# A change to a kernel

A Trainium2 kernel in raw Bass. Each change is traced through the code before it is run; then its result is given, and at the end why.

## The inputs

From the reference program:

~~~python
D_MODEL = 1024
BATCH = 1
SEQ = 256
DEPTH = 2
N_META = 16
D_RNN = D_MODEL
LRU_HEADS = 16
LRU_HEAD_DIM = D_RNN // LRU_HEADS
CONV_A = 4
LRU_C = 8.0
D_CONV = D_MODEL
CONV_B = 3
N_GROUPS = 4
EXPERTS_PER_GROUP = 8
N_EXPERTS = N_GROUPS * EXPERTS_PER_GROUP
TOP_K = 2
D_EXPERT = D_MODEL // 2
BLK = 128
N_MIXERS = 2
N_A_LAYERS = (DEPTH + 1) // 2
N_B_LAYERS = DEPTH // 2
ALPHA = (2.0 * DEPTH) ** 0.25
BETA = (8.0 * DEPTH) ** -0.25
LN_EPS = 1e-5
SSM_GROUP = 16
N_GROUPS_2 = D_MODEL // SSM_GROUP
SSM_STATE = 64
DT_MIN = 1e-3
DT_MAX = 1e-1
N_HEADS = 8
QK_NOPE = 128
QK_ROPE = 64
V_HEAD = 128
Q_LORA = 384
KV_LORA = 256
ROPE_THETA = 10000.0
Q_BLOCK = 128
SM_SCALE = (QK_NOPE + QK_ROPE) ** -0.5
NEG_INF = -1e30
D_FF = 4 * D_MODEL
N_A_LAYERS_2 = DEPTH // 2
N_B_LAYERS_2 = DEPTH - N_A_LAYERS_2
DN_ALPHA = (2 * DEPTH) ** 0.25
DN_BETA = (8 * DEPTH) ** -0.25
RMS_EPS = 1e-6
_drawn_inputs = setup_inputs
def setup_inputs(seed=0):
    out = dict(first_inputs(seed))
    for name, value in second_inputs(seed + 1).items():
        if name != "x":
            out[name + "_2"] = value
    return out
def setup_inputs(seed=0):
    import zlib
    import numpy as np
    out = dict(_drawn_inputs(seed))
    spreads = {}
    factors = {'lru_conv_b': 3.752,
     'lru_b_a': 8.0,
     'lru_b_i': 8.0,
     'moe_b_group': 8.0,
     'moe_b_expert': 7.02,
     'ssm_lam_re_2': 64.0,
     'ssm_lam_im_2': 45.768,
     'ssm_log_dt_2': 46.848,
     'ssm_b_re_2': 63.936,
     'ssm_b_im_2': 64.0,
     'ssm_c_re_2': 64.0,
     'ssm_c_im_2': 64.0,
     'kv_norm_g_2': 8.0,
     'q_norm_g_2': 8.0}
    for name, (base, spread) in spreads.items():
        noise = np.random.default_rng([zlib.crc32(name.encode()), seed]).standard_normal(out[name].shape)
        drawn = base * np.exp(spread * noise) if base else spread * noise
        out[name] = __import__('jax').numpy.asarray(drawn.astype(out[name].dtype))
    for name, factor in factors.items():
        out[name] = (out[name] * factor).astype(out[name].dtype)
    return out
~~~

## The kernel

This version passes the check below. Parts that the changes do not touch are left out, as marked.

~~~python
from contextlib import ExitStack
import math
import numpy as np
import concourse.bass as bass
from concourse import mybir
F32 = mybir.dt.float32
I32 = mybir.dt.int32
U32 = mybir.dt.uint32
ALU = mybir.AluOpType
ACT = mybir.ActivationFunctionType
AX = mybir.AxisListType
P = 128
D = 1024
DC = D // P
NMETA = 16
# ... lines 16 to 21 left out
NG, EPG = 4, 8
NE = NG * EPG
DE = D // 2
CAP = 32
ROUND_ROWS = NE * CAP
MAX_ROUNDS = -(-T // CAP)
# ... lines 28 to 34 left out
HEADS, NOPE, ROPE, VH = 8, 128, 64, 128
QL, KVL = 384, 256
SM_SCALE = (NOPE + ROPE) ** -0.5
# ... lines 38 to 45 left out
def first_and_second_block(nc, a, out):
    xs_dram = nc.dram_tensor("expert_rows_in", [MAX_ROUNDS * ROUND_ROWS, D], F32).ap()
    ys_dram = nc.dram_tensor("expert_rows_out", [MAX_ROUNDS * ROUND_ROWS, D], F32).ap()
    rot_dram = nc.dram_tensor("s5_rotations", [4, P, SLOT], F32).ap()
    ctx = ExitStack()
    with ctx:
        def sb(name, shape, dt=F32):
            return ctx.enter_context(nc.sbuf_tensor(name, shape, dt))
        ln_blocks = {"mix0": [0, 1, 2], "ffn0": [0, 1, 2], "mix1": [1, 2], "ffn1": [1, 2],
                     "s5": [1, 2], "mlp0": [1, 2], "mla": [1, 2], "mlp1": [1, 2]}
        ln_order = list(ln_blocks)
        shared, base = {}, {}
        def share(kind, counts):
            total = 0
            for name, n in counts:
                shared[name], base[name] = kind, total
                total += n
        for kind in ("var", "sd", "normed"):
            share(kind, [(f"{n}_{kind}", len(b)) for n, b in ln_blocks.items()])
        for kind in ("turned", "hT"):
            share(kind, [(f"x_{kind}", 6)] + [(f"{n}_{kind}", 2 * len(b)) for n, b in ln_blocks.items()])
        share("mixed", [(f"{n}_mixed", len(b)) for n, b in ln_blocks.items() if not n.startswith("ffn")])
        share("piece", [(f"{n}_piece", 7 if n.startswith("mlp") else 1) for n in ln_blocks if not n.startswith("ffn")])
# ... lines 69 to 80 stand in the diff
                                                 "maps_ready", "angles")])
        share("act_constants", [("lam_exp", 1), ("p_dt", 1), ("p_tanh", 1), ("p_sin", 4), ("s5_ncre", 1), ("a_tab", 3),
                                ("latent_rms", 2), ("ckvT", 1), ("cqT_a", 2), ("cqT", 1)])
        share("pe_constants", [("par_turned", 1), ("s5_coef_turned", 1), ("s5_bb_turned", 1), ("ckv_turned", 1),
                               ("cq_turned", 1), ("qr_turned", 2), ("kr_turned", 1)])
        share("evacuated", [("lru_evac", 16), ("sc_cg_out", 8), ("s5_g", 8), ("glu_sig", 8)])
        share("left_ready", [("lru_z", 8), ("sc_z", 8), ("s5_y", 8), ("glu_done", 8), ("oT", 8)])
        share("gated", [("lru_conv", 8), ("sc_gated", 8), ("s5_rotated", ST)])
        share("projected", [("lru_proj", 16), ("sc_cg", 8), ("glu_proj", 8)])
        share("projected_2", [("lru_gated", 8), ("sc_v", 8), ("s5_bu", ST), ("scores", 2 * HEADS)])
        share("projected_3", [("sc_bg", 8), ("s5_summed", ST), ("weighed", HEADS)])
        sems = {}
        def S(name):
            name = shared.get(name, name)
            if name not in sems:
                sems[name] = nc.alloc_semaphore(name)
            return sems[name]
        def nth(name, count):
            return S(name), base.get(name, 0) + count
# ... lines 100 to 104 left out
        rowb = sb("rowb", [P, D])
# ... lines 106 to 108 left out
        before = sb("before", [P, P])
        par = sb("par", [P, DC, 12])
        w_route = sb("w_route", [P, 2, DC, NG + NE])
        b_route = sb("b_route", [1, 2, NG + NE])
        iota_e = sb("iota_e", [P, NE])
# ... lines 114 to 119 left out
        gates = sb("gates", [P, 3, 2])
# ... lines 121 to 126 left out
        tmps = [tmp_a[:, :], multi[:, 2048:3072]]
        gain_bc, bias_bc = multi[:, 0:1024], multi[:, 1024:2048]
        xs_in = [multi[:, 256 * b:256 * b + 256] for b in range(2)]
        xT = [multi[:, 512 + 256 * b:768 + 256 * b].rearrange("p (k s) -> p k s", k=DC) for b in range(2)]
# ... lines 131 to 133 left out
        y_out = [multi[:, 1792 + 256 * b:2048 + 256 * b] for b in range(2)]
# ... lines 135 to 143 left out
        for i, (n, c0) in enumerate((("lru_x0", D), ("lru_x1", D + 512), ("lru_y0", 0), ("lru_y1", 512))):
            add(n, cols(lw, c0, 512), ("lru_proj", 4 * i + 4))
        def add_rows(prefix, w, pieces, stage, blocks):
            for j in range(pieces):
                over = (f"{stage}_mixed", blocks) if j == pieces - 1 else (f"{stage}_piece", j + 1)
# ... lines 149 to 164 left out
        def add_mlp(layer):
            for j in range(8):
                add(f"ff1_{layer}_{j}", cols(a["w_ff1_2"][layer], 512 * j, 512), (f"ff_proj{layer}", 4 * j + 4))
            add_rows(f"ff2_{layer}_", a["w_ff2_2"][layer], 8, f"mlp{layer}", 2)
        add_mlp(0)
        add("kv_a", cols(a["kv_w_a_2"], 0, KVL + ROPE), ("latent", 2))
# ... lines 171 to 181 left out
        for name, _, over in plan:
            if name.startswith("experts"):
# ... lines 184 to 193 left out
                turns = [t + NE // 2 for t in turns]
                for b in range(2):
                    for kind, s in order[b]:
                        holder[s] = (("down" if kind == "down" else "gate_up") + name[-1], NE - 1 + b)
# ... lines 198 to 203 left out
        def slot_wait(eng, name):
            eng.wait_ge(loaded[place[name]], 16 * (turn[name] + 1))
        def slot_view(name, k, n):
            return ring[:, place[name], 0:k * n].rearrange("p (k n) -> p k n", k=k)
        def region(start, *shape):
            n = 1
            for x in shape:
                n *= x
            v = work[:, start:start + n]
            if len(shape) == 2:
                return v.rearrange("p (a b) -> p a b", a=shape[0])
            if len(shape) == 3:
                return v.rearrange("p (a b c) -> p a b c", a=shape[0], b=shape[1])
            return v
# ... lines 218 to 228 left out
        sc_cv = [region(520 + 260 * b, TC) for b in range(2)]
        sc_a = region(1040, SEQ)
        sc_z = region(1300, DC, SEQ)
        early_rows = [region(1024 * i, 1024) for i in range(2)]
# ... lines 233 to 238 stand in the diff
        s5_t2 = region(10260, 1024)
        rot_k = region(10260, 4, SEQ)
        iota_t = region(11284, SEQ)
        s5_y = region(0, DC, SEQ)
# ... lines 243 to 248 left out
        s5_q1 = [t[:, 512 * b:512 * b + 512].rearrange("p (a n) -> p a n", a=2)
                 for t in (work[:, 9216:10240], rowb) for b in range(2)]
# ... lines 251 to 260 left out
        ckv = region(9472, 2, KVL + ROPE)
        cq = region(10112, 2, QL)
        ckvT = region(10880, KVL // P, SEQ)
        cqT = region(11392, QL // P, SEQ)
        cos_t = region(12160, 2, ROPE // 2)
        sin_t = region(12224, 2, ROPE // 2)
        ang = region(12288, 2, ROPE // 2)
# ... lines 268 to 274 stand in the diff
        rope_u = region(14656, 512)
        pos_i = sb("pos_i", [P, 2], I32)
        pos_f = sb("pos_f", [P, 2])
        inv_f = region(15168, ROPE // 2)
        g_kv = region(15200, KVL)
        g_q = region(15456, QL)
        qr_rot_b = [qr_rot, qr_in]
        kr2 = region(15840, 2, 2, ROPE)
# ... lines 283 to 296 left out
        def _(sp):
            def slot_free(when):
                if when:
                    sp.wait_ge(*nth(when[0], when[1]))
            def load_experts(l, name):
                order, before_ = expert_at[name]
                w = {"gate": a["moe_w_gate"][l], "up": a["moe_w_up"][l], "down": a["moe_w_down"][l]}
                def load_pair(e, step, first):
                    for b in range(2):
                        for kind, s in order[b]:
                            src = w[kind][e + b]
                            if kind == "down":
                                src = src.rearrange("(q p) n -> p q n", p=P)
                                dst = ring[:, s, :].rearrange("p (q n) -> p q n", q=4)
                            else:
                                src = src.rearrange("(p k) n -> p (k n)", k=DC)
                                dst = ring[:, s, :]
                            if first:
                                slot_free(free_when[name][s])
                            else:
                                sp.wait_ge(*nth(("down" if kind == "down" else "gate_up") + str(l), step * 2 + (b - 1)))
                            sp.dma_start(dst, src).then_inc(loaded[s], 16)
                load_pair(0, 0, True)
                with sp.Fori(1, NE // 2) as step:
                    load_pair(step * 2, step, False)
                sp.wait_ge(*nth(f"rounds_known{l}", 1))
                rounds = sp.value_load(rounds_i[0:1, l:l + 1], min_val=1, max_val=MAX_ROUNDS)
                with sp.If(rounds > 1):
                    sp.wait_ge(*nth(f"down{l}", NE))
                    with sp.Fori(1, rounds) as r:
                        with sp.Fori(0, NE) as e:
                            n = (r - 1) * NE + e
                            sp.wait_ge(*nth(f"more_ready{l}", n + 1))
                            for kind, s in (("gate", 0), ("up", 1), ("down", 2)):
                                src = w[kind][e]
                                if kind == "down":
                                    src = src.rearrange("(q p) n -> p q n", p=P)
                                    dst = ring[:, s, :].rearrange("p (q n) -> p q n", q=4)
                                else:
                                    src = src.rearrange("(p k) n -> p (k n)", k=DC)
                                    dst = ring[:, s, :]
                                sp.dma_start(dst, src).then_inc(S(f"more_loaded{l}"), 16)
                        sp.wait_ge(*nth(f"more_used{l}", r * NE))
                        sp.sem_inc(S("more_rounds"), 1)
                sp.end_ifs()
            for b, (t0, n) in enumerate(BLOCKS):
                src = a["meta_tokens"] if b == 0 else a["x"][0, t0 - NMETA:t0 - NMETA + n, :]
                sp.dma_start(hres[0:n, b, :], src).then_inc(S(f"x_loaded{b}"), 16)
# ... lines 345 to 347 left out
            for src, n in vec:
                sp.dma_start(rowb[r:r + n, :], src).then_inc(S("vectors_loaded"), 16)
                r += n
            for i, w in enumerate((a["lru_w_a"][0], a["lru_w_i"][0])):
                for j in range(2):
# ... lines 353 to 365 stand in the diff
                    for b in range(2):
                        sp.wait_ge(*nth(f"rot_stored{b}", 16 * (int(name[-1]) + 1)))
                n = 1
                for x in src.shape[1:]:
                    n *= x
                dst = ring[:, s, 0:n]
                if len(src.shape) == 3:
                    dst = dst.rearrange("p (k n) -> p k n", k=src.shape[1])
                sp.dma_start(dst, src).then_inc(loaded[s], 16)
            for b in (1, 2):
                sp.wait_ge(*nth("mlp1_normed", b))
                t0 = BLOCKS[b][0] - NMETA
                sp.dma_start(out[0, t0:t0 + P, :], hres[:, b, :]).then_inc(S("stored"), 16)
            sp.wait_ge(*nth("stored", 32))
        @block.gpsimd
        def _(pool):
            step = [0]
            def link(ins):
                step[0] += 1
                ins.then_inc(S("pool_step"), 1)
                pool.wait_ge(*nth("pool_step", step[0]))
# ... lines 387 to 389 left out
            for l in range(2):
                pool.dma_start(w_route[:, l, :, 0:NG],
                               a["moe_w_group"][l].rearrange("(p k) n -> p k n", k=DC)).then_inc(S("route_loaded"), 16)
                pool.dma_start(w_route[:, l, :, NG:NG + NE],
                               a["moe_w_expert"][l].rearrange("(p k) n -> p k n", k=DC)).then_inc(S("route_loaded"), 16)
                pool.dma_start(b_route[0:1, l, 0:NG], a["moe_b_group"][l:l + 1, :]).then_inc(S("route_loaded"), 16)
                pool.dma_start(b_route[0:1, l, NG:NG + NE],
# ... lines 397 to 402 left out
            nc.gpsimd.iota(iota_e[:, :], pattern=[[1, NE]], base=0, channel_multiplier=0,
                           allow_small_or_imprecise_dtypes=True).then_inc(S("consts"), 1)
            nc.gpsimd.iota(marks[:, :], pattern=[[CAP, MAX_ROUNDS - 1]], base=CAP, channel_multiplier=0,
                           allow_small_or_imprecise_dtypes=True).then_inc(S("consts"), 1)
            nc.gpsimd.iota(int_p[:, 0:1], pattern=[[0, 1]], base=0, channel_multiplier=1).then_inc(S("consts"), 1)
            def broadcast_rows(n):
                g, b = ln_rows[n]
                i = ln_order.index(n)
                if i > 0:
                    prev = ln_order[i - 1]
                    pool.wait_ge(*nth(f"{prev}_normed", len(ln_blocks[prev])))
                rows_at = (gain_bc, bias_bc)
                if n.startswith("ffn"):
                    rows_at = early_rows
                else:
                    for dst, src in ((gain_bc, g), (bias_bc, b)):
                        pool.dma_start(dst[0:1, :], src).then_inc(S("rows_loaded"), 16)
                pool.wait_ge(*nth("rows_loaded", 32 * (i + 1)))
                for dst, src in zip((gain_bc, bias_bc), rows_at):
                    nc.gpsimd.partition_broadcast(dst, src[0:1, :], P).then_inc(S("rows_ready"), 1)
            def rows_of(dram, r0, n):
                return dram[bass.ds(r0, n), :]
            def load_s5():
                for i, src in enumerate((a["ssm_lam_re_2"][0], a["ssm_lam_im_2"][0])):
                    pool.dma_start(pre[0:SG, i, :], src).then_inc(S("s5_loaded"), 16)
                pool.dma_start(pre[0:SG, 2, 0:1], a["ssm_log_dt_2"][0].rearrange("(g o) -> g o", o=1)).then_inc(S("s5_loaded"), 16)
                for dst, src in ((s5_br, a["ssm_b_re_2"][0]), (s5_bi, a["ssm_b_im_2"][0])):
                    pool.dma_start(dst[0:SS, :].rearrange("p (g c) -> p g c", c=SC),
                                   src.rearrange("g p c -> p g c")).then_inc(S("s5_loaded"), 16)
                for i, src in enumerate((a["ssm_c_re_2"][0], a["ssm_c_im_2"][0])):
                    pool.dma_start(s5_c[:, i], src.rearrange("(m q) c p -> (q c) m p", q=8)).then_inc(S("s5_loaded"), 16)
                nc.gpsimd.iota(iota_t, pattern=[[1, SEQ]], base=0, channel_multiplier=0,
                               allow_small_or_imprecise_dtypes=True).then_inc(S("iota_t"), 1)
            def moe(l):
                blocks = ln_blocks[f"ffn{l}"]
                nb = len(blocks)
                def scatter(signal):
                    for i, b in enumerate(blocks):
                        n = BLOCKS[b][1]
                        for k in range(2):
                            pool.indirect_dma_start(
                                out=xs_dram, out_offset=bass.IndirectOffsetOnAxis(ap=slots_u[0:n, i, k:k + 1], axis=0),
# ... lines 445 to 448 left out
                scatter(f"scattered{l}")
                if l == 0:
                    load_s5()
                for dst, src in zip(early_rows, ln_rows[f"ffn{l}"]):
                    pool.dma_start(dst[0:1, :], src).then_inc(S("rows_loaded"), 16)
# ... lines 454 to 467 stand in the diff
                    pool.wait_ge(*nth(f"more_zero{l}", 1))
                    with pool.Fori(1, rounds) as r:
                        for c in range(ROUND_ROWS // P):
                            pool.dma_start(rows_of(xs_dram, r * ROUND_ROWS + c * P, P), rowb[:, :])\
                                .then_inc(S(f"more_zeroed{l}"), 16)
                        pool.wait_ge(*nth(f"more_zeroed{l}", r * (16 * (ROUND_ROWS // P))))
                    with pool.Fori(1, MAX_ROUNDS) as r:
                        for c in range(ROUND_ROWS // P):
                            pool.dma_start(rows_of(ys_dram, r * ROUND_ROWS + c * P, P), rowb[:, :])\
                                .then_inc(S(f"more_cleared{l}"), 16)
                        pool.wait_ge(*nth(f"more_cleared{l}", r * (16 * (ROUND_ROWS // P))))
                    scatter(f"more_scattered{l}")
                    pool.wait_ge(*nth(f"more_scattered{l}", 32 * nb))
                    with pool.Fori(1, rounds) as r:
# ... lines 482 to 515 stand in the diff
            for c in range(ROUND_ROWS // P):
                pool.dma_start(xs_dram[P * c:P * c + P, :], rowb[:, :]).then_inc(S("rows_zeroed"), 16)
            moe(0)
            broadcast_rows("mix1")
            for g in range(8):
# ... lines 521 to 524 left out
            broadcast_rows("s5")
# ... lines 526 to 545 left out
            broadcast_rows("mlp0")
            broadcast_rows("mla")
# ... lines 548 to 551 left out
            for dst, src, n in ((inv_f, a["inv_freq"], ROPE // 2), (g_kv, a["kv_norm_g_2"], KVL), (g_q, a["q_norm_g_2"][0], QL)):
                pool.dma_start(dst[0:1, :], src.rearrange("(o n) -> o n", o=1)).then_inc(S("attn_rows"), 16)
            pool.wait_ge(*nth("attn_rows", 48))
            for dst in (inv_f, g_kv, g_q):
                nc.gpsimd.partition_broadcast(dst, dst[0:1, :], P).then_inc(S("attn_bc"), 1)
# ... lines 557 to 563 stand in the diff
                    for h in range(2):
                        j = 2 * i + h
                        if j >= 2:
                            pe.wait_ge(*nth(f"{n}_hT", j - 1))
                        for c in range(4):
                            mm = pe.transpose(ps[:, j % 2, c * P:c * P + m], hres[0:m, b, (4 * h + c) * P:(4 * h + c + 1) * P],
                                              ident[0:m, 0:m])
                        mm.then_inc(S(f"{n}_turned"), 1)
            def project(name, c, bank, t0, n, sem_):
                w = slot_view(name, DC, 512)
                for k in range(DC):
                    mm = pe.matmul(ps[:, bank, 0:n], w[:, k, P * c:P * c + P], hT[:, k, t0:t0 + n],
                                   start=(k == 0), stop=(k == DC - 1))
                mm.then_inc(S(sem_), 1)
            def rows_out(n, blocks, pieces, left, t_off):
# ... lines 579 to 589 left out
                for p_ in range(last - 1):
                    slot_wait(pe, pieces[p_])
                    for b in blocks:
                        mm = piece(p_, b)
                    mm.then_inc(S(f"{n}_piece"), 1)
                for b in blocks:
                    slot_wait(pe, pieces[last - 1])
                    mm = piece(last - 1, b)
                    if b == blocks[-1]:
# ... lines 599 to 605 stand in the diff
                        mm = pe.matmul(ps[32 * q:32 * q + 32, bank, 0:256].rearrange("p (u n) -> p u n", u=2),
                                       x[:, k, :], gu[:, k, :, P * q:P * q + P], start=(k == 0), stop=(k == DC - 1))
                return mm
            def down(hT_, bank, s):
                w = ring[:, s, :].rearrange("p (k n) -> p k n", k=4)
                for k in range(4):
                    for q in range(4):
                        mm = pe.matmul(ps[32 * q:32 * q + 32, bank, 0:256], hT_[:, 32 * k:32 * k + 32],
                                       w[:, k, 256 * q:256 * q + 256], start=(k == 0), stop=(k == 3))
                return mm
            def s5_constants(k):
# ... lines 617 to 621 left out
                if k == 5:
                    pe.wait_ge(*nth("s5_bb", 1))
                    for i, src in enumerate((s5_t0, s5_t1)):
                        for h in range(2):
                            for c in range(4):
                                mm = pe.transpose(ps[:, (0, 1, 6, 7)[2 * i + h], 256 + SS * c:256 + SS * c + SS],
                                                  src[0:SS, P * (4 * h + c):P * (4 * h + c + 1)], ident[0:SS, 0:SS])
# ... lines 629 to 635 left out
            def moe(l):
                blocks = ln_blocks[f"ffn{l}"]
                transposes(f"mix{l}", blocks, f"mix{l}_normed")
                pe.wait_ge(*nth(f"mix{l}_hT", 2 * len(blocks)))
# ... lines 640 to 642 left out
                for i, b in enumerate(blocks):
# ... lines 644 to 647 left out
                    mm = pe.matmul(ps[:, 7, 36 * i:36 * i + 36], ones[0:1, :], b_route[0:1, l, :],
                                   start=False, stop=(i == len(blocks) - 1), skip_group_check=True)
                mm.then_inc(S(f"logits{l}"), 1)
                pe.wait_ge(*nth(f"choice{l}", 1))
                nb = len(blocks)
                o = rowb[:, 800:800 + 32 * nb].rearrange("p (b e) -> p b e", b=nb)
# ... lines 654 to 661 left out
                order, turns0 = expert_at[f"experts{l}"]
                def expert(n, st, b, first=False):
                    o_ = dict(order[b])
                    g, d_ = o_["gate"], o_["down"]
                    pe.wait_ge(*nth(f"xs_loaded{l}_{b}", (st + 1) * 16))
                    for h in range(2):
                        mm = pe.transpose(ps[:, b, P * h:P * h + P], xs_in[b][:, P * h:P * h + P], ident[:, :])
                    mm.then_inc(S(f"xs_turned{l}"), 1)
# ... lines 670 to 676 stand in the diff
                    pe.wait_ge(*nth(f"hidT_ready{l}", n + 1))
                    pe.wait_ge(loaded[d_], (st + (turns0[d_] + 1)) * 16)
                    if not first:
                        pe.wait_ge(*nth(f"y_ready{l}", n - 1))
# ... lines 681 to 689 left out
                with pe.Fori(PREP_STEPS if l == 0 else 1, NE // 2) as i:
# ... lines 691 to 693 left out
                with pe.If(rounds > 1):
                    pe.wait_ge(*nth(f"y_ready{l}", NE))
                    with pe.Fori(1, rounds) as r:
                        with pe.Fori(0, NE) as e:
                            n = (r - 1) * NE + e
                            pe.wait_ge(*nth(f"more_xs{l}", (n + 1) * 16))
                            for h in range(2):
                                mm = pe.transpose(ps[:, 0, P * h:P * h + P], xs_in[0][:, P * h:P * h + P], ident[:, :])
# ... lines 702 to 708 stand in the diff
                            down(hidT[0], 4, 2).then_inc(S(f"more_used{l}"), 1)
                pe.end_ifs()
            pe.wait_ge(*nth("ident", 1))
            transposes("x", [0, 1, 2], None)
            pe.wait_ge(*nth("vectors_loaded", 16 * 7))
            for c in range(DC):
                mm = pe.transpose(ps[:, 7, 12 * c:12 * c + 12], rowb[0:12, P * c:P * c + P], ident[0:12, 0:12])
# ... lines 716 to 747 left out
            for m in range(DC):
                for i, kind in enumerate(("cg", "v", "bg")):
                    j = 3 * m + i
                    name = f"sc_{kind}{m // 4}"
# ... lines 752 to 755 left out
                    bank = 2 + 3 * (m % 2) + i
                    t0, n = (t_first, TC) if kind != "bg" else (NMETA, SEQ)
                    project(name, m % 4, bank, t0, n, f"sc_{kind}")
# ... lines 759 to 801 left out
            for m in range(DC):
                for i, kind in enumerate("vg"):
                    name = f"glu_{kind}{m // 4}"
# ... lines 805 to 815 left out
            def mlp(layer, before_):
                transposes(before_, [1, 2], f"{before_}_normed")
                pe.wait_ge(*nth(f"{before_}_hT", 4))
                for c in range(DFF // P):
                    name = f"ff1_{layer}_{c // 4}"
                    if c % 4 == 0:
                        slot_wait(pe, name)
                    if c >= 4:
                        pe.wait_ge(*nth(f"ff_relu{layer}", c - 3))
                    project(name, c % 4, 2 + c % 4, NMETA, SEQ, f"ff_proj{layer}")
                pe.wait_ge(*nth(f"ff_sq{layer}", DFF // P))
                rows_out(f"mlp{layer}", [1, 2], [f"ff2_{layer}_{j}" for j in range(8)], ff, NMETA)
# ... lines 828 to 830 left out
            for name, n, bank in (("kv_a", KVL + ROPE, 2), ("q_a", QL, 4)):
                slot_wait(pe, name)
                w = slot_view(name, DC, n)
                for b in range(2):
                    for k in range(DC):
                        mm = pe.matmul(ps[:, bank + b, 0:n], hT[:, k, NMETA + P * b:NMETA + P * b + P], w[:, k, :],
# ... lines 837 to 860 left out
            for b in range(2):
                for hh in range(2):
                    bank = (7, 0, 1, 6)[2 * b + hh]
                    for k in range(2):
                        mm = pe.matmul(ps[:, bank, :].rearrange("p (h n) -> p h n", h=4), ckvT[:, k, P * b:P * b + P],
# ... lines 866 to 879 left out
            for b in range(2):
                bank = (7, 0)[b]
                pe.wait_ge(*nth("values_out", b + 1))
                for hh in range(2):
                    w = slot_view(f"q_b{hh}", 3, 768).rearrange("p k (h n) -> p k h n", h=4)
                    for k in range(3):
                        mm = pe.matmul(ps[:, bank, 256 * hh:256 * hh + 256].rearrange("p (h n) -> p h n", h=4),
                                       cqT[:, k, P * b:P * b + P], w[:, k, :, NOPE:NOPE + ROPE],
# ... lines 888 to 940 left out
        def _(act):
            A = nc.scalar.activation
            step = [0]
            def link(ins):
                step[0] += 1
                ins.then_inc(S("act_step"), 1)
                act.wait_ge(*nth("act_step", step[0]))
# ... lines 948 to 972 left out
            def moe(l):
                blocks = ln_blocks[f"ffn{l}"]
# ... lines 975 to 982 left out
                act.wait_ge(*nth(f"scattered{l}", 32 * nb))
                act.wait_ge(*nth(f"mix{l}_normed", nb))
                def load_rows(row0, b):
                    act.dma_start(xs_in[b], xs_dram[bass.ds(row0, CAP), :].rearrange("s (q c) -> (s q) c", q=4))\
                        .then_inc(S(f"xs_loaded{l}_{b}"), 16)
                def expert(n, b):
                    act.wait_ge(*nth(f"gate_up{l}", n + 1))
# ... lines 990 to 1007 left out
                with act.If(rounds > 1):
                    with act.Fori(1, rounds) as r:
                        with act.Fori(0, NE) as e:
                            n = (r - 1) * NE + e
                            act.wait_ge(*nth(f"more_gate_up{l}", n + 1))
# ... lines 1013 to 1074 left out
            def mlp(layer, before_):
                deviations(before_)
                evac_turned(before_, [1, 2])
                for c in range(DFF // P):
                    act.wait_ge(*nth(f"ff_proj{layer}", c + 1))
                    A(ff[:, c, :], ps[:, 2 + c % 4, 0:SEQ], ACT.Relu).then_inc(S(f"ff_relu{layer}"), 1)
# ... lines 1081 to 1088 left out
            for i, (bank, n, full, dst) in enumerate(((2, KVL, KVL + ROPE, ckv), (4, QL, QL, cq))):
                for b in range(2):
                    act.wait_ge(*nth("latent", 2 * i + b + 1))
                    A(dst[:, b, :], ps[:, bank + b, 0:full], ACT.Copy).then_inc(S("latent_out"), 1)
# ... lines 1093 to 1133 left out
        def _(dve):
            V = nc.vector
            step = [0]
            def link(ins):
                step[0] += 1
                ins.then_inc(S("dve_step"), 1)
                dve.wait_ge(*nth("dve_step", step[0]))
# ... lines 1141 to 1146 left out
            def normalised(n, i, b, write):
                m = BLOCKS[b][1]
                x = tmps[i % 2][0:m, :]
                if i == 0:
                    dve.wait_ge(*nth("rows_ready", 2 * (ln_order.index(n) + 1)))
# ... lines 1152 to 1156 left out
                src, dst, bias = write(x, hres[0:m, b, :], bias_bc[0:m, :])
                V.scalar_tensor_tensor(out=dst, in0=src, scalar=mean_var[0:m, i, 3:4], in1=bias, op0=ALU.mult, op1=ALU.add)\
                    .then_inc(S(f"{n}_normed"), 1)
            def plain(x, dst, bias):
                return x, dst, bias
            def to_packed(x, dst, bias):
                return packed(x), two(dst, P), packed(bias)
            def mix_norm(n, write=plain):
                blocks = ln_blocks[n]
                for i, b in enumerate(blocks):
                    m = BLOCKS[b][1]
                    dve.wait_ge(*nth(f"{n}_mixed", i + 1))
                    link(V.scalar_tensor_tensor(out=tmps[i % 2][0:m, :], in0=hres[0:m, b, :], scalar=ALPHA,
# ... lines 1170 to 1173 left out
            def route(l):
                nb = len(ln_blocks[f"ffn{l}"])
                rt, rb = tmp_a[:, :], rowb[:, :]
# ... lines 1177 to 1185 left out
                em, ind = v3(rb, 0, NE), v3(rb, 96, NE)
                o1, o2 = v3(rb, 192, NE), v3(rb, 288, NE)
                both = v3(rb, 800, NE)
                rank, cmp8 = v3(rb, 384, NE), v3(rb, 480, MAX_ROUNDS - 1)
# ... lines 1190 to 1194 left out
                def first_index(values, top, w, scratch, dst):
                    link(V.tensor_tensor(scratch, values, wide(top, w), ALU.is_lt))
                    link(V.scalar_tensor_tensor(out=scratch, in0=scratch, scalar=BIG, in1=iot(w), op0=ALU.mult, op1=ALU.add))
                    link(V.tensor_reduce(dst, scratch, AX.X, ALU.min))
# ... lines 1199 to 1202 left out
                V.tensor_copy(em, lo[:, :, NG:NG + NE])
# ... lines 1204 to 1210 left out
                for j in range(nb):
                    V.tensor_tensor(em4[:, j], em4[:, j], pen[:, j].unsqueeze(2).to_broadcast([P, NG, EPG]), ALU.add)\
                        .then_inc(S(f"masked{l}"), 1)
                dve.wait_ge(*nth(f"masked{l}", nb))
                for v, ix, o, last in ((v1, i1, o1, False), (v2, i2, o2, True)):
                    link(V.tensor_reduce(v, em, AX.X, ALU.max))
                    first_index(em, v, NE, ind, ix)
                    link(V.tensor_tensor(o, iot(NE), wide(ix, NE), ALU.is_equal))
# ... lines 1219 to 1232 left out
                V.tensor_copy(gates[:, 0:nb, 0], p1)
                link(V.tensor_tensor(gates[:, 0:nb, 1], p1, vexp, ALU.mult))
                dve.wait_ge(*nth(f"ranks{l}", 1))
                link(V.tensor_copy(rank, ps[:, 6, 0:32 * nb].rearrange("p (b e) -> p b e", b=nb)))
                for k, (o, ix, rk) in enumerate(((o1, i1, rk1), (o2, i2, rk2))):
# ... lines 1238 to 1242 left out
                    link(V.scalar_tensor_tensor(out=rk, in0=p2, scalar=float(ROUND_ROWS - CAP), in1=rk, op0=ALU.mult, op1=ALU.add))
                    link(V.scalar_tensor_tensor(out=rk, in0=ix, scalar=float(CAP), in1=rk, op0=ALU.mult, op1=ALU.add))
# ... lines 1245 to 1323 left out
            def prep_maps(k):
                if k == 0:
                    dve.wait_ge(*nth("s5_bb_turned", 1))
                    for i in range(2):
                        for h in range(2):
                            src = ps[:, (0, 1, 6, 7)[2 * i + h], 256:512].rearrange("p (c n) -> p c n", c=4)
                            for eo in range(2):
                                V.tensor_scalar(maps[:, i, 4 * h:4 * h + 4, SS * eo:SS * eo + SS], src, even_odd[:, eo:eo + 1], None,
# ... lines 1332 to 1357 left out
            def moe(l):
                blocks = ln_blocks[f"ffn{l}"]
                mix_norm(f"mix{l}", to_packed)
                route(l)
                def expert(n, b, pre_, xb, gb, yb):
                    dve.wait_ge(*nth(f"{pre_[0]}{l}", n + 1))
                    V.tensor_copy(xT[b].rearrange("p (q h) s -> p h q s", h=2),
                                  ps[:, xb, 0:256].rearrange("p (h s q) -> p h q s", h=2, q=4)).then_inc(S(f"{pre_[1]}{l}"), 1)
                    dve.wait_ge(*nth(f"{pre_[2]}{l}", n + 1))
                    V.tensor_tensor(hid[b], silu[b], ps[:, gb, P:2 * P], ALU.mult).then_inc(S(f"{pre_[3]}{l}"), 1)
                names_ = ("xs_turned", "xT_ready", "silu", "hid_ready")
                def pair(i, first, beside=None):
                    for b in range(2):
                        n = i * 2 + b
# ... lines 1372 to 1378 stand in the diff
                pair(0, True)
                if l == 0:
                    for st in range(1, PREP_STEPS):
                        pair(st, False, s5_constants)
                with dve.Fori(PREP_STEPS if l == 0 else 1, NE // 2) as i:
                    pair(i, False)
                rounds = dve.value_load(rounds_i[0:1, l:l + 1], min_val=1, max_val=MAX_ROUNDS)
                with dve.If(rounds > 1):
                    with dve.Fori(1, rounds) as r:
                        with dve.Fori(0, NE) as e:
                            n = (r - 1) * NE + e
                            expert(n, 0, ("more_turned", "more_xT", "more_silu", "more_hid"), 0, 2, 4)
                            dve.wait_ge(*nth(f"more_used{l}", n + 1))
                            V.tensor_copy(y_out[0], ps[:, 4, 0:256]).then_inc(S(f"more_y{l}"), 1)
                dve.end_ifs()
                nb = len(blocks)
# ... lines 1395 to 1405 stand in the diff
                    if i >= 1:
                        normalised(f"ffn{l}", i - 1, blocks[i - 1], plain)
                normalised(f"ffn{l}", nb - 1, blocks[nb - 1], plain)
            V.memset(eps_t[:, 0:1], LN_EPS)
# ... lines 1410 to 1539 left out
            def mlp(layer):
                for c in range(DFF // P):
                    dve.wait_ge(*nth(f"ff_relu{layer}", c + 1))
                    V.tensor_tensor(ff[:, c, :], ff[:, c, :], ff[:, c, :], ALU.mult).then_inc(S(f"ff_sq{layer}"), 1)
                mix_norm(f"mlp{layer}")
# ... lines 1545 to 1555 left out
            def rotate(x, dst, nh, b):
                h = ROPE // 2
# ... lines 1558 to 1561 left out
                link(V.tensor_tensor(u[1], x[:, :, h:ROPE], s, ALU.mult))
                link(V.tensor_tensor(dst[:, :, 0:h], u[0], u[1], ALU.subtract))
                V.tensor_tensor(u[0], x[:, :, 0:h], s, ALU.mult)
                link(V.tensor_tensor(u[1], x[:, :, h:ROPE], c, ALU.mult))
                return V.tensor_tensor(dst[:, :, h:ROPE], u[0], u[1], ALU.add)
# ... lines 1567 to 1569 left out
            for i, (x, n, g, sem_) in enumerate(((ckv, KVL, g_kv, "kv_normed"), (cq, QL, g_q, "q_normed"))):
                for b in range(2):
                    V.scalar_tensor_tensor(out=x[:, b, 0:n], in0=x[:, b, 0:n], scalar=sq_sum[:, 8 + 2 * i + b:9 + 2 * i + b],
                                           in1=g, op0=ALU.mult, op1=ALU.mult).then_inc(S(sem_), 1)
            dve.wait_ge(*nth("a_tab", 3))
            for b in range(2):
                link(rotate(ckv[:, b:b + 1, KVL:KVL + ROPE], kr2[:, b, 0:1, :], 1, b))
# ... lines 1577 to 1581 left out
            for b in range(2):
                dve.wait_ge(*nth("q_rope", b + 1))
                src = ps[:, (7, 0)[b], :].rearrange("p (h n) -> p h n", h=HEADS)
                rotate(src, qr_rot_b[b], HEADS, b).then_inc(S("q_rotated"), 1)
# ... lines 1586 to 1619 left out
def kernel(**inputs):
# ... lines 1621 to 1626 left out
    for name, value in inputs.items():
        v = _np.ascontiguousarray(value)
        arrays[f"in_{name}"] = v
        args[name] = nc.dram_tensor(f"in_{name}", v.shape, _mybir.dt.from_np(v.dtype), kind="ExternalInput").ap()
# ... lines 1631 to 1637 left out
~~~

## The check

Each version is built for the chip and then run in the instruction-level simulator with its race detector on. The run must end, and the outputs must be finite and agree with the reference within bounds. A version can fail by a data race, a semaphore race, a deadlock, NaN or inf, wrong values, a read of memory that it has not written, or a refusal by the build. The simulator fills memory that was never written with NaN and refuses most reads of bytes that still belong to an earlier tile.

## Change 1, to the kernel above

~~~diff
--- before.py
+++ after.py
@@ -69,12 +69,14 @@
         for kind in ("gate_up", "silu", "hid_ready", "hid_turned", "hidT_ready", "down", "y_ready", "xs_turned", "xT_ready"):
             share(kind, [(f"{kind}{l}", NE) for l in range(2)])
         for b in range(2):
-            share(f"y_stored_{b}", [(f"y_stored{l}_{b}", 64 * (NE // 2)) for l in range(2)])
+            share(f"y_stored_{b}", [(f"y_stored{l}_{b}", 16 * (NE // 2)) for l in range(2)])
             share(f"xs_loaded_{b}", [(f"xs_loaded{l}_{b}", 16 * (NE // 2)) for l in range(2)])
         for kind in ("logits", "choice", "ranks", "glog", "gexp", "vdiff", "vexp", "slots_ready", "rounds_known"):
             share(kind, [(f"{kind}{l}", 1) for l in range(2)])
-        for kind, each in (("masked", 1), ("scattered", 32), ("gathered", 32), ("rowb_free", 1)):
+        for kind, each in (("masked", 1), ("scattered", 32)):
             share(kind, [(f"{kind}{l}", each * (3 - l)) for l in range(2)])
+        for i in range(3):
+            share(f"gathered_{i}", [(f"gathered{l}_{i}", 32) for l in range(2)])
         for kind in ("ff_proj", "ff_relu", "ff_sq"):
             share(kind, [(f"{kind}{l}", DFF // P) for l in range(2)])
         share("dve_constants", [(n, 1) for n in ("par_ready", "lam", "soft", "p_half", "p_theta", "s5_coef", "s5_bb",
@@ -233,6 +235,7 @@
         pre = work[:, 3348:3348 + 24 * 64].rearrange("p (a b) -> p a b", a=24)
         s5_br, s5_bi, s5_t0, s5_t1 = (region(4884 + 1024 * i, 1024) for i in range(4))
         s5_c = region(8980, 2, DC, SS)
+        expert_rows = [[region(4884 + 1024 * (2 * i + k), 1024) for k in range(2)] for i in range(3)]
         maps = region(8192 + 4096, 4, DC, P)
         rot = [region(4884 + 2048 * b, 4, 2, SEQ) for b in range(2)]
         s5_cm = [region(10004, P), region(10132, P)]
@@ -268,7 +271,6 @@
         angk = region(12352, 2, ROPE // 2)
         qr_in = region(12416, HEADS, ROPE)
         qr_rot = region(12928, HEADS, ROPE)
-        kr_rot = region(13440, 2, ROPE)
         prob = [region(13568 + 256 * b, SEQ) for b in range(2)] + [region(12416 + 256 * b, SEQ) for b in range(2)]
         probT = [region(14080 + 256 * b, 2, P) for b in range(2)]
         sq_sum = region(14592, 64)
@@ -353,13 +355,15 @@
                     sp.dma_start(w_gates[64 * j:64 * j + 64, i],
                                    w.rearrange("(m j) d e -> j d m e", j=2)[j]).then_inc(S("gates_loaded"), 16)
             names = [entry[0] for entry in plan]
-            after_experts = {names[names.index(f"experts{l}") + 4]: l for l in range(2)}
+            after_experts = {names[names.index(f"experts{l}") + 3]: l for l in range(2)}
             for name, src, _ in plan:
                 if name in ("experts0", "experts1"):
                     load_experts(int(name[-1]), name)
                     continue
                 if name in after_experts:
-                    sp.wait_ge(*nth(f"gathered{after_experts[name]}", 64))
+                    layer = after_experts[name]
+                    for i in range(len(ln_blocks[f"ffn{layer}"])):
+                        sp.wait_ge(*nth(f"gathered{layer}_{i}", 32))
                 s = place[name]
                 slot_free(free_when[name])
                 if name.startswith("s5_rot"):
@@ -454,14 +458,13 @@
                 def store(n, b, row0, sem_, ready):
                     pool.wait_ge(*nth(ready, n))
                     pool.sem_inc(S("pool_seen"), 1)
-                    for q in range(4):
-                        pool.dma_start(ys_dram[bass.ds(row0, CAP), 256 * q:256 * q + 256],
-                                       y_out[b][32 * q:32 * q + 32, :]).then_inc(S(sem_), 16)
+                    pool.dma_start(ys_dram[bass.ds(row0, CAP), :].rearrange("s (q c) -> q s c", q=4), y_out[b])\
+                        .then_inc(S(sem_), 16)
                 with pool.Fori(0, NE // 2) as i:
                     for b in range(2):
                         store(i * 2 + (b + 1), b, i * (2 * CAP) + CAP * b, f"y_stored{l}_{b}", f"y_ready{l}")
                 for b in range(2):
-                    pool.wait_ge(*nth(f"y_stored{l}_{b}", 64 * (NE // 2)))
+                    pool.wait_ge(*nth(f"y_stored{l}_{b}", 16 * (NE // 2)))
                 rounds = pool.value_load(rounds_i[0:1, l:l + 1], min_val=1, max_val=MAX_ROUNDS)
                 with pool.If(rounds > 1):
                     nc.gpsimd.memset(rowb[:, :], 0.0).then_inc(S(f"more_zero{l}"), 1)
@@ -482,34 +485,28 @@
                         with pool.Fori(0, NE) as e:
                             n = (r - 1) * NE + e
                             row0 = r * ROUND_ROWS + e * CAP
-                            for q in range(1):
-                                pool.dma_start(xs_in[0], rows_of(xs_dram, row0, CAP).rearrange("s (q c) -> (s q) c", q=4))\
-                                    .then_inc(S(f"more_xs{l}"), 16)
+                            pool.dma_start(xs_in[0], rows_of(xs_dram, row0, CAP).rearrange("s (q c) -> (s q) c", q=4))\
+                                .then_inc(S(f"more_xs{l}"), 16)
                             pool.wait_ge(*nth(f"more_xs{l}", (n + 1) * 16))
                             nc.gpsimd.sem_inc(S(f"more_ready{l}"), 1)
                             store(n + 1, 0, row0, f"more_stored{l}", f"more_y{l}")
-                            pool.wait_ge(*nth(f"more_stored{l}", (n + 1) * 64))
+                            pool.wait_ge(*nth(f"more_stored{l}", (n + 1) * 16))
                 pool.end_ifs()
                 def gather(table):
                     for i, b in enumerate(blocks):
                         n = BLOCKS[b][1]
-                        if i >= 2:
-                            pool.wait_ge(*nth(f"ffn{l}_normed", i - 1))
-                        if i >= 1:
-                            pool.wait_ge(*nth(f"rowb_free{l}", i))
-                        for k, dst in enumerate((tmps[i % 2], rowb[:, :])):
+                        for k in range(2):
                             pool.indirect_dma_start(
-                                out=dst[0:n, :], out_offset=None, in_=table,
+                                out=expert_rows[i][k][0:n, :], out_offset=None, in_=table,
                                 in_offset=bass.IndirectOffsetOnAxis(ap=slots_u[0:n, i, k:k + 1], axis=0))\
-                                .then_inc(S(f"gathered{l}"), 16)
-                        if i == 0:
-                            broadcast_rows(f"ffn{l}")
+                                .then_inc(S(f"gathered{l}_{i}"), 16)
                 with pool.If(rounds < 2):
                     gather(ys_dram[0:ROUND_ROWS, :])
                 pool.end_ifs()
                 with pool.If(rounds > 1):
                     gather(ys_dram)
                 pool.end_ifs()
+                broadcast_rows(f"ffn{l}")
             broadcast_rows("mix0")
             pool.wait_ge(*nth("par_ready", 1))
             link(nc.gpsimd.memset(rowb[:, :], 0.0))
@@ -557,7 +554,7 @@
             broadcast_rows("mlp1")
         @block.tensor
         def _(pe):
-            def transposes(n, blocks, hold, src=None, width=4):
+            def transposes(n, blocks, hold):
                 for i, b in enumerate(blocks):
                     m = BLOCKS[b][1]
                     pe.wait_ge(*nth(hold, i + 1)) if hold else pe.wait_ge(*nth(f"x_loaded{b}", 16))
@@ -599,7 +596,7 @@
                         mm.then_inc(S(f"{n}_piece"), 1)
                     slot_wait(pe, pieces[last])
                     piece(last, b).then_inc(S(f"{n}_mixed"), 1)
-            def gate_up(eng, x, b, bank, g):
+            def gate_up(x, bank, g):
                 gu = ring[:, g:g + 2, :].rearrange("p u (k n) -> p k u n", k=DC)
                 for k in range(DC):
                     for q in range(4):
@@ -670,7 +667,7 @@
                     pe.wait_ge(*nth(f"xT_ready{l}", n + 1))
                     pe.wait_ge(loaded[g], (st + (turns0[g] + 1)) * 16)
                     pe.wait_ge(loaded[g + 1], (st + (turns0[g + 1] + 1)) * 16)
-                    mm = gate_up(pe, xT[b], b, 2 + b, g)
+                    mm = gate_up(xT[b], 2 + b, g)
                     mm.then_inc(S(f"gate_up{l}"), 1)
                     pe.wait_ge(*nth(f"hid_ready{l}", n + 1))
                     pe.transpose(ps[:, 6 + b, 0:P], hid[b], ident[:, :]).then_inc(S(f"hid_turned{l}"), 1)
@@ -702,7 +699,7 @@
                             mm.then_inc(S(f"more_turned{l}"), 1)
                             pe.wait_ge(*nth(f"more_xT{l}", n + 1))
                             pe.wait_ge(*nth(f"more_loaded{l}", (n + 1) * 48))
-                            gate_up(pe, xT[0], 0, 2, 0).then_inc(S(f"more_gate_up{l}"), 1)
+                            gate_up(xT[0], 2, 0).then_inc(S(f"more_gate_up{l}"), 1)
                             pe.wait_ge(*nth(f"more_hid{l}", n + 1))
                             pe.transpose(ps[:, 6, 0:P], hid[0], ident[:, :]).then_inc(S(f"more_hid_turned{l}"), 1)
                             pe.wait_ge(*nth(f"more_hidT{l}", n + 1))
@@ -1372,7 +1369,7 @@
                         expert(n, b, names_, b, 2 + b, 4 + b)
                         dve.wait_ge(*nth(f"down{l}", n + 1))
                         if not first:
-                            dve.wait_ge(*nth(f"y_stored{l}_{b}", i * 64))
+                            dve.wait_ge(*nth(f"y_stored{l}_{b}", i * 16))
                         V.tensor_copy(y_out[b], ps[:, 4 + b, 0:256]).then_inc(S(f"y_ready{l}"), 1)
                         if beside:
                             beside(n)
@@ -1395,11 +1392,12 @@
                 for i, b in enumerate(blocks):
                     m = BLOCKS[b][1]
                     x = tmps[i % 2][0:m, :]
-                    dve.wait_ge(*nth(f"gathered{l}", 32 * (i + 1)))
-                    link(V.tensor_scalar(x, x, gates[0:m, i, 0:1], None, ALU.mult))
-                    V.scalar_tensor_tensor(out=x, in0=rowb[0:m, :], scalar=gates[0:m, i, 1:2], in1=x, op0=ALU.mult, op1=ALU.add)\
-                        .then_inc(S(f"rowb_free{l}"), 1)
-                    dve.wait_ge(*nth(f"rowb_free{l}", i + 1))
+                    dve.wait_ge(*nth(f"gathered{l}_{i}", 32))
+                    y1, y2 = (t[0:m, :] for t in expert_rows[i])
+                    if i >= 2:
+                        dve.wait_ge(*nth(f"ffn{l}_normed", i - 1))
+                    link(V.tensor_scalar(x, y1, gates[0:m, i, 0:1], None, ALU.mult))
+                    link(V.scalar_tensor_tensor(out=x, in0=y2, scalar=gates[0:m, i, 1:2], in1=x, op0=ALU.mult, op1=ALU.add))
                     link(V.scalar_tensor_tensor(out=two(x, DC), in0=unpacked(hres[0:m, b, :]), scalar=ALPHA, in1=two(x, DC),
                                                 op0=ALU.mult, op1=ALU.add))
                     statistics(f"ffn{l}", i, b)
~~~

### Trace

1. Hunks in order.
 - Semaphore shares: `y_stored` span 64 to 16 per step. `gathered` becomes `gathered_0..2`, 32 per layer. `rowb_free` goes.
 - New `expert_rows`: six 1024-column pieces of `work` from 4884.
 - `kr_rot` removed.
 - SP: `after_experts` moves from +4 to +3 and waits on each block's `gathered`.
 - Pool `store`: four DMAs become one, through `"s (q c) -> q s c"`. Waits become 16 per trip, in the further rounds too. The `range(1)` loop is unrolled.
 - `gather`: writes `expert_rows`, loses its two waits, and `broadcast_rows` moves after both If blocks.
 - PE: unused arguments of `transposes` and `gate_up` go.
 - DVE: `y_stored` factor is 16, and the combine reads `expert_rows`.

2. Do the `y_stored` values agree? Trip 0: one DMA per `b`, so the count is 16. At `i=1` DVE waits `i * 16` = 16, at `i=8` 128, and at the last, `i=15`, 240. The final Pool wait is 16*16 = 256. Layer 1 starts at base 256, the new share span. In further rounds, `n=0` waits 16 and each trip adds 16. `store` issues trip `i` only after `y_ready`, which DVE raises after the wait on the previous store, so only one DMA per `b` is in flight on its semaphore. Counts are right.

3. Does the merged store keep the mapping? Partition 32q+s of `y_out[b]` went to row s, columns 256q on. The new destination walks q, then s, then c, while the source walks partitions 0..127 in that same order. Both hold 32768 elements. The SBUF side takes partitions from dim 0 alone, as the Trainium skill's SBUF page requires. Shapes are [4,32,256] against [128,256]. The Trainium skill does not say whether the builder demands equal rank, so some risk of a refusal remains without a line that shows one.

4. `gathered` values: two indirect DMAs per block give 32. Layer 0 waits 32 on each of three semaphores; layer 1 has base 32, so DVE and SP wait 64 on `gathered_0` and `gathered_1`. `gathered_2` is untouched in layer 1. The Ifs `rounds < 2` and `rounds > 1` exclude each other, so one gather runs. The full 32 implies both DMAs have landed.

5. Can the earlier SP wait deadlock? SP stops before the name at +3 until the gathers land. The gathers need `y_stored`, which needs the experts' weights, and `load_experts` is already behind SP. In the further rounds SP's share also lies inside `load_experts`. Pool's `broadcast_rows("ffn")` needs `mix{l}_normed` and `rows_loaded`, both raised earlier. No cycle.

6. The removed waits: `ffn_normed` protected `tmps[0]` from the third gather, and `rowb_free` protected `rowb`. Gathers no longer touch either. DVE writes `tmps[0]` again at i=2 after `dve.wait_ge(*nth(f"ffn{l}_normed", i - 1))`, value 1, raised by `normalised(..., 0, ...)` emitted in trip i=1. `tmps[1]` is `multi[2048:3072]` and overlaps `y_out[1]` (2048..2304). DVE's wait on `gathered` follows Pool's wait for all `y_stored`, so those reads are over. The broadcasts into `multi[0:2048]` sit behind the same wait. These are closed.

7. Who owns the new bytes in layer 0? Pieces run 4884, 5908, 6932, 7956, 8980, 10004, ending 11028. They cover `s5_br`, `s5_bi`, `s5_t0`, `s5_t1`, `s5_c`, `s5_cm` and 768 columns of `s5_t2`. `iota_t` at 11284 and `maps` at 12288 stay clear; `pre` ends at 4884. `load_s5` fills part of this in `moe(0)`, and `pair(st, False, s5_constants)` consumes it in the early steps. Gathers wait on stores, which wait on `y_ready` up to 32, which follows DVE's preparation steps. Whether `s5_c` is finished there lies in left-out lines.

8. Who owns them in layer 1? Two blocks use 4884..8980. That is exactly `rot = [region(4884 + 2048 * b, 4, 2, SEQ) ...]`: 4884..6932 and 6932..8980. These buffers are read by the DMAs that fill `rot_dram`, counted by `rot_stored{b}`. SP waits on them, `16 * (int(name[-1]) + 1)`, so each `b` reaches 64 over four tables, eight stores.

9. When are those stores? Pool runs `moe(0)`, `broadcast_rows("mix1")`, `for g in range(8):`, four left-out lines, then `broadcast_rows("s5")`. Eight trips match the eight stores, and the call of `moe(1)` must fall among the same four lines. That leaves about three for a readiness wait, a DMA and its increment. So layer 1's gathers come after the rot stores on Pool's queue.

10. Is the end of the last stores (g=6, g=7) waited for before the gather overwrites the bytes? Reuse of two buffers needs waits up to 48 only. The printed wait for 64 is SP's, before loading the last rotation table. SP's result does not feed Pool: the gather waits `y_stored`, `y_ready`, and through them `loaded` for expert weights, issued independently of the rotation loads. No printed line gives Pool, DVE or ACT the count 64.

11. Does the queue order close it? Both are Pool-issued DMAs. The Trainium skill's DMA page says that nothing orders DMAs across the 16 engines, and that the completion semaphore is the ordering an author has. Its promise that a later completion implies finished earlier reads holds only within one engine's queue, while gather rows may ride other engines than the store of the same partition. Previously the gather wrote `tmps` and `rowb`, so this pair did not exist. The left-out lines could still hold a wait.

12. Remaining: `kr_rot` has no printed reader (`rotate` writes `kr2`), and the PE signature changes match the printed callers. The DVE operands are SBUF with [P,1] scalars, and `link` orders the two dependent steps.

13. Weighing: counts, mapping and the broadcast move hold. The riskiest access is layer 1's gather into the `rot` buffers, with no printed wait on the last `rot_stored`. Second comes the rank difference of the merged store. The forecast is a race between the last rotation stores' reads and the layer 1 gathers' writes, held with moderate confidence because the Pool loop's body is left out.

Verdict before the run: it fails with a data race (chance of passing: 45 in 100).

### Result

The version passed the check.

## Why change 1 passed

A near version failed with a semaphore race:

~~~text
SemaphoreRace: DVE (I-6466) waits for semaphore $121 gathered >= 32, which can be met by Pool (I-709) (incremented it to 16), Pool (I-712) (incremented it to 32) and also by Pool (I-721) (incremented it to 80), Pool (I-724) (incremented it to 96): on hardware the wait may pass after either.
~~~

From that version to this one (the hunks that bear on the fault; 7 others are left out):

~~~diff
--- before.py
+++ after.py
@@ -74,6 +74,8 @@
         for kind in ("logits", "choice", "ranks", "glog", "gexp", "vdiff", "vexp", "slots_ready", "rounds_known"):
             share(kind, [(f"{kind}{l}", 1) for l in range(2)])
-        for kind, each in (("masked", 1), ("scattered", 32), ("gathered", 32)):
+        for kind, each in (("masked", 1), ("scattered", 32)):
             share(kind, [(f"{kind}{l}", each * (3 - l)) for l in range(2)])
+        for i in range(3):
+            share(f"gathered_{i}", [(f"gathered{l}_{i}", 32) for l in range(2)])
         for kind in ("ff_proj", "ff_relu", "ff_sq"):
             share(kind, [(f"{kind}{l}", DFF // P) for l in range(2)])
@@ -361,5 +362,7 @@
                     continue
                 if name in after_experts:
-                    sp.wait_ge(*nth(f"gathered{after_experts[name]}", 32 * (3 - after_experts[name])))
+                    layer = after_experts[name]
+                    for i in range(len(ln_blocks[f"ffn{layer}"])):
+                        sp.wait_ge(*nth(f"gathered{layer}_{i}", 32))
                 s = place[name]
                 slot_free(free_when[name])
@@ -498,5 +500,5 @@
                                 out=expert_rows[i][k][0:n, :], out_offset=None, in_=table,
                                 in_offset=bass.IndirectOffsetOnAxis(ap=slots_u[0:n, i, k:k + 1], axis=0))\
-                                .then_inc(S(f"gathered{l}"), 16)
+                                .then_inc(S(f"gathered{l}_{i}"), 16)
                 with pool.If(rounds < 2):
                     gather(ys_dram[0:ROUND_ROWS, :])
@@ -1391,6 +1393,8 @@
                     m = BLOCKS[b][1]
                     x = tmps[i % 2][0:m, :]
-                    dve.wait_ge(*nth(f"gathered{l}", 32 * (i + 1)))
+                    dve.wait_ge(*nth(f"gathered{l}_{i}", 32))
                     y1, y2 = (t[0:m, :] for t in expert_rows[i])
+                    if i >= 2:
+                        dve.wait_ge(*nth(f"ffn{l}_normed", i - 1))
                     link(V.tensor_scalar(x, y1, gates[0:m, i, 0:1], None, ALU.mult))
                     link(V.scalar_tensor_tensor(out=x, in0=y2, scalar=gates[0:m, i, 1:2], in1=x, op0=ALU.mult, op1=ALU.add))
~~~

The weakest point is the wait that guards each block's gathered rows. With the `rowb_free` wait gone, nothing in `gather` holds later gathers back: in layer 0 six indirect DMAs can be in flight. Each block now counts alone, `.then_inc(S(f"gathered{l}_{i}"), 16)`, and DVE waits `dve.wait_ge(*nth(f"gathered{l}_{i}", 32))`. Within a layer only that block's two DMAs raise the counter, so 32 means both landed. Layer 1 waits for 64 on `gathered_0` and `gathered_1`, after layer 0's 32.

The near version shared one `gathered`. DVE (I-6466) waited for 32, which Pool (I-709) and (I-712) could meet, but also (I-721) and (I-724), shown at 80 and 96. Those two are likely block 2's gathers; the message does not name blocks. DVE could then read block 0's rows before they land. The checker's message states that rule, and the Trainium skill's DMA page warns of the same when two DMAs in flight share a semaphore.

The earlier kernel also used one counter, but `pool.wait_ge(*nth(f"rowb_free{l}", i))` released the next block's gathers only after DVE had passed its wait.

The added `ffn{l}_normed` wait orders reuse of `tmps[0]`; the message does not test it.

The trace in hindsight. The forecast in step 13, built on steps 10 and 11, went wrong. "No printed line gives Pool, DVE or ACT the count 64" is true of the printed lines, but the body of `for g in range(8):` is not printed, and step 11 itself conceded a wait could stand there. Step 13 then ranked the missing evidence as the finding. Step 10 also had no line for "issued independently of the rotation loads": one SP loop issues expert weights and rotation tables in the order of `plan`, and the printed lines do not show whether the `s5_rot` entries stand before or after `experts1`. The run reports no race on those bytes; which line or simulator rule orders them cannot be told from the printed code, and chip order is not run.

Step 6 took the removed waits as guards of `tmps` and `rowb` only. `rowb_free` also kept one block's gathers apart from the next on a shared counter. Step 4 recounted 32 and 64 correctly without asking why the counter had been split in three; the removed `rowb_free` line beside the new `gathered{l}_{i}` names showed it.

Step 7 left out `rot_k`, which starts at 10260 like `s5_t2` and so also lies under the last layer 0 piece, and the part of `s5_q1` in `work[:, 9216:10240]`, which lies under the last two.

To carry over. When a wait between successive DMAs is removed so that they can all be in flight, check that no DMA which a consumer's wait does not count can help to meet it, for example with one semaphore per block.
